# A change to a kernel

A Trainium2 kernel in raw Bass. Each change is traced through the code before it is run; then its result is given, and at the end why.

## The inputs

From the reference program:

~~~python
D_MODEL = 2048
BATCH = 1
SEQ = 256
DEPTH = 2
N_MIXERS = 4
WIDTH = D_MODEL
EPS = 1e-6
CONV_WIDTH = 31
HG_HEAD_DIM = 128
HG_HEADS = WIDTH // HG_HEAD_DIM
HG_CHUNK = 64
DA_HEAD_DIM = 128
DA_HEADS = WIDTH // (2 * DA_HEAD_DIM)
DA_V_DIM = 2 * DA_HEAD_DIM
ROPE_THETA = 500000.0
ROPE_DIM = DA_HEAD_DIM // 4
Q_BLOCK = 128
FN_GROUPS = 8
FN_GROUP_DIM = WIDTH // FN_GROUPS
N_CONV = len(range(0, DEPTH, N_MIXERS))
N_HGRN = len(range(1, DEPTH, N_MIXERS))
N_DIFF = len(range(2, DEPTH, N_MIXERS))
N_FNET = len(range(3, DEPTH, N_MIXERS))
DEPTH_2 = 1
NUM_MIXERS = 2
ATT_HEAD_DIM = 64
ATT_Q_HEADS = D_MODEL // ATT_HEAD_DIM
ATT_KV_HEADS = ATT_Q_HEADS // 8
ATT_GROUP = ATT_Q_HEADS // ATT_KV_HEADS
WINDOW = 128
ATT_BLOCK = WINDOW
ROPE_THETA_2 = 10000.0
QKV_WIDTH = (ATT_Q_HEADS + 2 * ATT_KV_HEADS) * ATT_HEAD_DIM
SSM_D_INNER = 2 * D_MODEL
SSM_HEAD_DIM = 64
SSM_HEADS = SSM_D_INNER // SSM_HEAD_DIM
SSM_GROUPS = 8
SSM_HEADS_PER_GROUP = SSM_HEADS // SSM_GROUPS
def setup_inputs(seed=0):
    out = dict(first_inputs(seed))
    for name, value in second_inputs(seed + 1).items():
        if name != "x":
            out[name + "_2"] = value
    return out
def setup_inputs(seed=0):
    import zlib
    import numpy as np
    out = dict(_drawn_inputs(seed))
    spreads = {}
    factors = {'conv_norm': 3.629,
     'conv_dw_b': 2.884,
     'conv_ln_g': 4.503,
     'conv_ln_b': 5.29,
     'hgrn_o_norm': 5.939,
     'mixer_norm_2': 8.0,
     'ffn_norm_2': 6.002,
     'attn_q_norm_2': 8.0,
     'attn_k_norm_2': 8.0,
     'attn_sinks_2': 41.104}
    for name, (base, spread) in spreads.items():
        noise = np.random.default_rng([zlib.crc32(name.encode()), seed]).standard_normal(out[name].shape)
        drawn = base * np.exp(spread * noise) if base else spread * noise
        out[name] = jnp.asarray(drawn.astype(out[name].dtype))
    for name, factor in factors.items():
        out[name] = (out[name] * factor).astype(out[name].dtype)
    return out
~~~

## The kernel

This version passes the check below. Parts that the changes do not touch are left out, as marked.

~~~python
from contextlib import ExitStack
import numpy as np
import concourse.bass as bass
from concourse import mybir
F32 = mybir.dt.float32
F32R = mybir.dt.float32r
I32 = mybir.dt.int32
ACT = mybir.ActivationFunctionType
ALU = mybir.AluOpType
AX = mybir.AxisListType
P = 128
D = 2048
S = 256
TB = S // P
KT = D // P
GC = 512
CK = 2
CPG = KT // CK
SLOTS = 4
EPS = 1e-6
TAPS = 31
PE_TAPS = 6
DVE_TAPS = TAPS - PE_TAPS
STEPS = DVE_TAPS + 1
ADD_STEP = 14
PAD = TAPS // 2
VP = S + 2 * PAD + 2
HPG = GC // P
HD = 64
QH = D // HD
KVH = QH // 8
D_FF = 5632
FKT = D_FF // P
FJ = D_FF // GC
FCH = FKT // CK
LEVELS = [64, 32, 16, 8, 4, 2, 1]
TWO_PI = 2 * np.pi
LN_MIN = 2.0 ** -64
(R_DWB, R_LNG, R_LNB, R_NORM0, R_NORM1, R_NORM2, R_NORM3, R_F0, R_F1, R_B0, R_B1) = range(TAPS, TAPS + 11)
ROWS = TAPS + 11
# ... lines 41 to 48 left out
        self.last = {k: i for i, (k, c) in enumerate(self.seq) if c == chunks - 1}
# ... lines 50 to 52 left out
    def pair(self, k):
        return (self.pair0 + k) % 2
    def base(self, j):
        return self.chunk0 + j * len(self.seq)
    def done(self, j, k):
        return self.base(j) + self.last[k] + 1
    def use(self, j, k):
        return self.uses0[self.pair(k)] + j * self.uses_per[self.pair(k)] + k // 2
    def end(self, k):
        return self.last[k] + 1
# ... lines 63 to 72 left out
def is_first(j):
    return isinstance(j, int) and j == 0
class Hooks(dict):
    def put(self, tick, step):
        self.setdefault(tick, []).append(step)
        return self
    def later(self, ticks):
        return Hooks({t - ticks: steps for t, steps in self.items() if t >= ticks})
    def with_(self, other):
        for t, steps in other.items():
            self.setdefault(t, []).extend(steps)
        return self
def build(nc, t, out):
    ph = phases()
    ctx = ExitStack()
    with ctx:
        def sb(stack, name, shape, dt=F32):
            return stack.enter_context(nc.sbuf_tensor(name, shape, dt))
        def sem(name):
            return ctx.enter_context(nc.semaphore(name))
# ... lines 93 to 96 left out
        h_hi = sb(ctx, "h_hi", [P, KT, S], F32R)
        h_lo = sb(ctx, "h_lo", [P, KT, S], F32R)
        fg = sb(ctx, "fg", [P, TB, GC])
        ident = sb(ctx, "ident", [P, P])
        feat = sb(ctx, "feat", [P, KT, ROWS])
# ... lines 102 to 122 left out
        y_lo = sb(conv_s, "y_lo", [P, KT, S], F32R)
        vpad = sb(conv_s, "vpad", [P, KT, VP])
        cy = sb(conv_s, "cy", [P, KT, S])
        szt = sb(conv_s, "szt", [P, KT, S])
        atok = sb(conv_s, "atok", [P, TB, GC])
        sg = sb(conv_s, "sg", [P, TB, GC])
        rows = cy[0:ROWS, 0:8, :].rearrange("p a b -> p (a b)")
        ln_std = sb(conv_s, "ln_std", [P, S])
        ln_rstd = sb(conv_s, "ln_rstd", [P, S])
        conv_s.close()
        hs = ExitStack()
        o_all = sb(hs, "o_all", [P, 4, TB, GC])
        qtok = sb(hs, "qtok", [P, TB, GC])
# ... lines 136 to 144 left out
        E = sb(hs, "E", [P, 2, 2, HPG, S])
        ST = sb(hs, "ST", [P, 2, HPG, 2, P])
# ... lines 147 to 160 left out
        PT = sb(yl2, "PT", [P, 2, 3 * P])
# ... lines 162 to 169 left out
        acc = ctx.enter_context(nc.psum_tensor("acc", [P, 2, TB, GC], F32))
        T = ctx.enter_context(nc.psum_tensor("T", [P, 4, 512], F32))
        T01 = T[:, 0:2, :]
        T23 = T[:, 2:4, :]
        raw_in = [sem(f"raw_in{s}") for s in range(SLOTS)]
        hi_ready, split_ready, chunk_used = sem("hi_ready"), sem("split_ready"), sem("chunk_used")
        pair_free = [sem("pair_free0"), sem("pair_free1")]
        small_in, table_in, x_in = sem("small_in"), sem("table_in"), [sem(f"x_in{k}") for k in range(4)]
        const_ready, feat_T, feat_ready = sem("const_ready"), sem("feat_T"), sem("feat_ready")
        lb_diff, lb_ready = sem("lb_diff"), sem("lb_ready")
        x_done = sem("x_done")
        n_sq, n_ms, n_std, n_rstd, n_T, n_hi, n_lo = (sem(f"norm_{s}") for s in ("sq", "ms", "std", "rstd", "T", "hi", "lo"))
        c_a, c_sg, c_v, c_T, c_pad, c_tap = (sem(f"conv_{s}") for s in ("a", "sg", "v", "T", "pad", "tap"))
        c_diag, c_sums = sem("conv_diag"), sem("conv_sums")
        c_z, c_zT, c_zc, c_mean, c_d, c_sq, c_var, c_std, c_n, c_act, c_g, c_hi, c_lo = (
# ... lines 185 to 195 left out
        def rounded(ap):
            return ap.bitcast(F32)
        def flat(ap):
            return ap.rearrange("p a b -> p (a b)")
        def group_columns(k):
            return slice(k * GC, (k + 1) * GC)
        def slots(base, i):
            return base + i, i % SLOTS, base * (16 // SLOTS) + 16 * (i // SLOTS + 1)
        block = ctx.enter_context(nc.Block())
        @block.sync
        def _(sp):
            for k in range(4):
                sp.dma_start(x[:, :, group_columns(k)], t["x"].rearrange("a (b p) d -> p (a b) d", p=P)[:, :, group_columns(k)]
                             ).then_inc(x_in[k], 16)
            def stream(name, j, source):
                base = ph[name].base(j)
                for i, (k, c) in enumerate(ph[name].seq):
                    n, slot, _ = slots(base, i)
                    W, col = source(k)
                    if not (isinstance(n, int) and n < SLOTS):
                        sp.wait_ge(split_ready, n - SLOTS + 1)
                    sp.dma_start(raw[:, slot, :, :], W[c * CK * P:(c + 1) * CK * P, bass.ds(col, GC)]
                                 .rearrange("(k p) n -> p k n", p=P)).then_inc(raw_in[slot], 16)
            W = t["conv_w_in"][0]
            ab = lambda j: stream("conv_ab", j, lambda k: (W, k * D + j * GC))
            ab(0)
            with sp.Fori(1, 4) as j:
                ab(j)
            stream("conv_z", 0, lambda k: (W, 2 * D + k * GC))
            stream("conv_out", 0, lambda k: (t["conv_w_out"][0], k * GC))
            with sp.Fori(0, 4) as j:
                stream("hgrn", j, lambda k: (t["hgrn_w_in"][0], k * D + j * GC))
            stream("hgrn_z", 0, lambda k: (t["hgrn_w_in"][0], 4 * D + k * GC))
            stream("hgrn_out", 0, lambda k: (t["hgrn_w_out"][0], k * GC))
            stream("kv_q", 0, lambda k: (t["attn_w_qkv_2"][0], (k - 1) * GC if k else D))
            stream("att_out", 0, lambda k: (t["attn_w_o_2"][0], k * GC))
            with sp.Fori(0, FJ) as j:
                stream("gate_up", j, lambda k: (t[("ffn_w_gate_2", "ffn_w_up_2")[k]][0], j * GC))
            stream("down", 0, lambda k: (t["ffn_w_down_2"][0], k * GC))
            for k in range(4):
                sp.wait_ge(out_ready, k + 1)
                sp.dma_start(out.rearrange("a (b p) d -> p (a b) d", p=P)[:, :, group_columns(k)],
                             x[:, :, group_columns(k)]).then_inc(out_done, 16)
            sp.wait_ge(out_done, 64)
        @block.gpsimd
        def _(pool):
            nc.gpsimd.memset(eps[:, :], EPS).then_inc(const_ready, 1)
            nc.gpsimd.memset(ones[:, :], 1.0 / D).then_inc(const_ready, 1)
            nc.gpsimd.memset(vpad[:, :, :], 0.0).then_inc(const_ready, 1)
        @block.tensor
        def _(pe):
            def transposes(dst, src, done):
                for q in range(4):
                    for tb in range(TB):
                        at = (q % 2) * S + tb * P
                        last = nc.tensor.transpose(dst[:, q // 2, at:at + P], src[:, tb, q * P:(q + 1) * P], ident[:, :])
                last.then_inc(done, 1)
            def stream(name, j, hi, lo, hooks=None, need=None):
                p = ph[name]
                base = p.base(j)
                for i, (k, c) in enumerate(p.seq):
                    n, slot, _ = slots(base, i)
                    if need is not None and k == 0:
                        need(c)
                    if c == 0 and not (isinstance(p.use(j, k), int) and p.use(j, k) == 0):
                        pe.wait_ge(pair_free[p.pair(k)], 2 * p.use(j, k))
                    pe.wait_ge(split_ready, n + 1)
                    for kk in range(CK):
                        for tb in range(TB):
                            kt = c * CK + kk
                            o, a = acc[:, p.pair(k), tb, :], slice(tb * P, (tb + 1) * P)
                            nc.tensor.matmul(o, hi[:, kt, a], w_hi[:, slot, kk, :], start=kt == 0, stop=False)
                            nc.tensor.matmul(o, hi[:, kt, a], w_lo[:, slot, kk, :], start=False, stop=False)
                            last = nc.tensor.matmul(o, lo[:, kt, a], w_hi[:, slot, kk, :], start=False,
                                                    stop=kt == p.chunks * CK - 1)
                    last.then_inc(chunk_used, 1)
                    for f in (hooks or {}).get(i, ()):
                        f()
            def x_turn(s, k, free=None):
                if s == 0:
                    pe.wait_ge(x_in[k], 16)
                else:
                    pe.wait_ge(x_done, 4 * (s - 1) + k + 1)
                if k and s:
                    pe.wait_ge(n_lo, 4 * s + k)
                elif k > 1:
                    pe.wait_ge(n_lo, k - 1)
                if free is not None:
                    pe.wait_ge(*free)
                transposes(T23 if s == 0 and k % 2 else T01, x[:, :, group_columns(k)], n_T)
            def x_turns(name, s, free):
                at = Hooks()
                for k in range(4):
                    at.put(ph[name].end(k) + (4 if ph[name].last[k] == ph[name].last.get(0, 0) + 2 else 2),
                           lambda k=k: x_turn(s, k, free if k == 0 else None))
                return at
            def normed(s):
                return lambda c: pe.wait_ge(n_lo, 4 * s + c // 2 + 1)
            pe.wait_ge(small_in, 16 * 11)
            for kt in range(KT):
                last = nc.tensor.transpose(T[:, 2 + kt // 8, (kt % 8) * ROWS:(kt % 8 + 1) * ROWS],
                                           rows[:, kt * P:(kt + 1) * P], ident[0:ROWS, 0:ROWS])
            last.then_inc(feat_T, 1)
            x_turn(0, 0)
            pe.wait_ge(feat_ready, 2)
            x_turn(0, 1)
            def v_turn(j):
                pe.wait_ge(c_v, j + 1)
                if not is_first(j):
                    pe.wait_ge(c_pad, 2 * j)
                transposes(T01, atok, c_T)
            def tap_sum(j, q):
                if q == 0:
                    pe.wait_ge(c_pad, 2 * (j + 1))
# ... lines 310 to 318 left out
            def tap_sums(j):
                at = Hooks()
                for q in range(4):
                    at.put(8 + 2 * q, lambda q=q: tap_sum(j, q))
                return at
            def ab(j):
                if is_first(j):
                    stream("conv_ab", j, h_hi, h_lo, Hooks().put(0, lambda: x_turn(0, 2)).put(1, lambda: x_turn(0, 3)), normed(0))
                else:
                    stream("conv_ab", j, h_hi, h_lo, tap_sums(j - 1).put(4, lambda: v_turn(j - 1)))
            ab(0)
            ab(1)
            with pe.Fori(2, 4) as j:
                ab(j)
            def z_turn(k):
                pe.wait_ge(c_z, k + 1)
                if k == 0:
                    pe.wait_ge(c_pad, 8)
                else:
                    pe.wait_ge(c_zc, 2 * k)
                transposes(T01, sg, c_zT)
            def mean(j):
                pe.wait_ge(c_tap, 4 * STEPS * (j + 1) if j == 3 else 4 * (3 * STEPS + ADD_STEP + 1))
                for kt in range(4 * j, 4 * j + 4):
                    last = nc.tensor.matmul(T[:, 2, 0:S], ones[:, :], cy[:, kt, :], start=kt == 0, stop=kt == KT - 1)
                if j == 3:
                    last.then_inc(c_mean, 1)
# ... lines 346 to 360 left out
            stream("conv_out", 0, y_hi, y_lo, x_turns("conv_out", 1, (c_zc, 8)), lambda c: pe.wait_ge(c_lo, c // 2 + 1))
            def turn(j, i, src):
                pe.wait_ge(g_raw, 4 * j + i + 1)
                if i == 2:
                    pe.wait_ge(g_act, 5 * j + 1)
                elif i == 0 and not is_first(j):
                    pe.wait_ge(g_o, 2 * j)
                transposes(T23 if i == 1 else T01, src, g_T)
# ... lines 369 to 390 left out
            def process(j):
                at = Hooks().put(0, lambda: turn(j, 0, qtok)).put(1, lambda: turn(j, 1, aftok)).put(3, lambda: turn(j, 2, abtok))
                for l in range(9):
                    at.put(10 + 2 * l, lambda l=l: level(j, l))
                return at.put(28, lambda: av(j))
            def qaai(j):
                if is_first(j):
                    stream("hgrn", j, h_hi, h_lo, x_turns("conv_out", 1, None).later(32), normed(1))
                else:
                    stream("hgrn", j, h_hi, h_lo, process(j - 1))
# ... lines 401 to 404 left out
            def gated_turn(k):
                pe.wait_ge(g_y, k + 1)
                if k:
                    pe.wait_ge(g_lo, 2 * k)
                transposes(T23, sz, g_yT)
# ... lines 410 to 415 left out
            def k_turn():
                pe.wait_ge(a_rp, 1)
                for h in range(KVH):
                    for tb in range(TB):
                        last = nc.tensor.transpose(T[:, h // 2, (h % 2) * S + tb * P:(h % 2) * S + tb * P + P],
                                                   kdup[:, tb, h, :, :].rearrange("p a b -> p (a b)"), ident[:, :])
                last.then_inc(a_T, 1)
            def q_turn(g):
                pe.wait_ge(a_rp, g + 2)
                pe.wait_ge(a_cp, 2)
                if g:
                    pe.wait_ge(a_ptc, 8 * g)
                transposes(T01, ar, a_T)
# ... lines 429 to 449 left out
            def mix_v(g, i):
                for h in (2 * i, 2 * i + 1):
# ... lines 452 to 455 left out
                    nc.tensor.matmul(o(1), PT[:, h % 2, P:2 * P], v(0), start=True, stop=False)
                    nc.tensor.matmul(o(1), PT[:, h % 2, 2 * P:3 * P], v(1), start=False, stop=True).then_inc(a_o, 1)
            def y_turn(g):
                pe.wait_ge(a_y, g + 1)
                transposes(T23, ay, a_yT)
# ... lines 461 to 474 left out
            def f_turn(j):
                pe.wait_ge(f_y, j + 1)
                if not is_first(j):
                    pe.wait_ge(f_l, 2 * j)
                transposes(T01, fg, f_T)
            def gu(j):
                if is_first(j):
                    stream("gate_up", j, h_hi, h_lo, x_turns("att_out", 3, None).later(32), normed(3))
                else:
                    stream("gate_up", j, h_hi, h_lo, Hooks().put(3, lambda: f_turn(j - 1)))
# ... lines 485 to 487 left out
                gu(j)
            stream("down", 0, f_hi, f_lo, Hooks().put(3, lambda: f_turn(FJ - 1)),
                   lambda c: pe.wait_ge(f_l, 2 * (c // 2 + 1)))
        @block.scalar
        def _(act):
            A = nc.scalar.activation
            for dst, src in ((ident[:, :], t["c_ident"]), (rows[R_NORM0:R_NORM0 + 1, :], t["conv_norm"]),
                             (rows[0:TAPS, :], t["conv_dw"][0]), (rows[R_DWB:R_DWB + 1, :], t["conv_dw_b"]),
                             (rows[R_LNG:R_LNG + 1, :], t["conv_ln_g"]), (rows[R_LNB:R_LNB + 1, :], t["conv_ln_b"]),
                             (rows[R_NORM1:R_NORM1 + 1, :], t["hgrn_norm"]),
                             (rows[R_NORM2:R_NORM2 + 1, :], t["mixer_norm_2"]), (rows[R_NORM3:R_NORM3 + 1, :], t["ffn_norm_2"]),
                             (rows[R_F0:R_F0 + 2, :], t["hgrn_lb_fwd"]), (rows[R_B0:R_B0 + 2, :], t["hgrn_lb_bwd"])):
                act.dma_start(dst, src).then_inc(small_in, 16)
            def tables():
                for dst, src in ((lmask[:, :, :], t["c_lmask"]), (wmask[:, :], t["c_wmask"]),
                                 (inv_freq[:, :], t["c_inv_freq"][0].partition_broadcast(P)),
                                 (onorm[:, :], t["hgrn_o_norm"][0].partition_broadcast(P)),
                                 (qkn[:, 0, :], t["attn_q_norm_2"][0].partition_broadcast(P)),
                                 (qkn[:, 1, :], t["attn_k_norm_2"][0].partition_broadcast(P)),
                                 (sinks[:, :], t["attn_sinks_2"][0].partition_broadcast(P)),
                                 (posi[:, :], t["positions_2"].rearrange("a (b p) -> p (a b)", p=P))):
                    act.dma_start(dst, src, allow_slow_non_contiguous=True).then_inc(table_in, 16)
            def stream(name, j, hooks=None):
                base = ph[name].base(j)
                for i in range(len(ph[name].seq)):
                    n, slot, loads = slots(base, i)
                    act.wait_ge(raw_in[slot], loads)
                    if not (isinstance(n, int) and n < SLOTS):
                        act.wait_ge(chunk_used, n - SLOTS + 1)
                    A(w_hi[:, slot, :, :], raw[:, slot, :, :], ACT.Copy).then_inc(hi_ready, 1)
                    for f in (hooks or {}).get(i, ()):
                        f()
            def evacuate(name, j, k, norm, dst, func=ACT.Copy, done=None):
                act.wait_ge(n_rstd, norm + 1)
                act.wait_ge(chunk_used, ph[name].done(j, k))
                for tb in range(TB):
                    A(dst[:, tb, :], acc[:, ph[name].pair(k), tb, :], func, scale=rs[:, norm, tb:tb + 1]).then_inc(pair_free[ph[name].pair(k)], 1)
                nc.scalar.drain().then_inc(done, 1)
            def x_hi(s, k):
                act.wait_ge(n_T, 4 * s + k + 1)
                bank = 2 * (k % 2) if s == 0 else 0
                for q in range(4):
                    kt = 4 * k + q
                    last = A(h_hi[:, kt, :], T[:, bank + q // 2, (q % 2) * S:(q % 2 + 1) * S], ACT.Copy,
                             scale=feat[:, kt, R_NORM0 + s:R_NORM0 + s + 1])
                last.then_inc(n_hi, 1)
            def x_squares(s, k):
                if s == 0:
                    act.wait_ge(x_in[k], 16)
                else:
                    act.wait_ge(x_done, 4 * (s - 1) + k + 1)
                nc.scalar.drain()
                for tb in range(TB):
                    last = A(fg[:, tb, :], x[:, tb, group_columns(k)], ACT.Square, accum_out=ssq[:, tb, k:k + 1])
                last.then_inc(n_sq, 1)
            def x_std(s):
                if s == 0:
                    act.wait_ge(const_ready, 3)
                act.wait_ge(n_ms, s + 1)
                A(rms[:, 1, :], rms[:, 0, :], ACT.Sqrt, scale=1.0 / D, bias=eps[:, 0:1]).then_inc(n_std, 1)
            def x_norm(name, s):
                at = Hooks()
                for k in range(4):
                    e = ph[name].end(k)
                    at.put(e + 3, lambda k=k: x_squares(s, k)).put(e + 4, lambda k=k: x_hi(s, k))
                return at.put(ph[name].end(3) + 5, lambda: x_std(s))
            act.wait_ge(feat_T, 1)
            for b in range(2):
                A(feat[:, 8 * b:8 * b + 8, :].rearrange("p a b -> p (a b)"), T[:, 2 + b, 0:8 * ROWS], ACT.Copy).then_inc(feat_ready, 1)
            act.wait_ge(feat_ready, 2)
            def bounds_out():
                act.wait_ge(lb_diff, 2)
                for d in range(2):
                    A(lbt[:, d, 1, :], lbt[:, d, 0, :], ACT.Sigmoid, scale=-1.0)
                    A(lbt[:, d, 0, :], lbt[:, d, 0, :], ACT.Sigmoid).then_inc(lb_ready, 1)
            def pad_copy(j):
                act.wait_ge(c_T, j + 1)
                for b in range(2):
                    A(vpad[:, bass.ds(4 * j + 2 * b, 2), PAD:PAD + S], T[:, b, :].rearrange("p (a b) -> p a b", a=2),
                      ACT.Copy).then_inc(c_pad, 1)
            def diagonals(j, q):
                if q >= 2 or not is_first(j):
                    act.wait_ge(c_sums, 4 * j + q - 1)
                for i in range(PE_TAPS):
                    last = A(diag[:, q % 2, i, :], ident[:, :], ACT.Copy,
                             scale=flat(feat[:, bass.ds(4 * j + q, 1), DVE_TAPS + i:DVE_TAPS + i + 1]))
                last.then_inc(c_diag, 1)
            def v_steps(j):
                at = Hooks().put(2, lambda: b_out(j)).put(6, lambda: pad_copy(j))
                for q, tick in enumerate((4, 7, 10, 12)):
                    at.put(tick, lambda q=q: diagonals(j, q))
                return at
            def a_out(j):
                if not is_first(j):
                    act.wait_ge(c_T, j)
                evacuate("conv_ab", j, 0, 0, atok, ACT.Copy, c_a)
            def b_out(j):
                evacuate("conv_ab", j, 1, 0, sg, ACT.Sigmoid, c_sg)
            def ab(j):
                at = Hooks()
                if is_first(j):
                    for k in range(4):
                        at.put(k, lambda k=k: x_hi(0, k)).put(4 + k // 2, lambda k=k: x_squares(0, k))
                    at.put(6, lambda: x_std(0)).put(7, tables).put(12, bounds_out)
                else:
                    at = v_steps(j - 1)
                stream("conv_ab", j, at.put(10, lambda: a_out(j)))
            ab(0)
            ab(1)
            with act.Fori(2, 4) as j:
                ab(j)
            def z_out(k):
                if k:
                    act.wait_ge(c_zT, k)
                evacuate("conv_z", 0, k, 0, sg, ACT.Silu, c_z)
            def z_copy(k):
                act.wait_ge(c_zT, k + 1)
                for b in range(2):
                    A(szt[:, 4 * k + 2 * b:4 * k + 2 * b + 2, :].rearrange("p a b -> p (a b)"), T[:, b, :],
                      ACT.Copy).then_inc(c_zc, 1)
            at = v_steps(3)
            for k in range(3):
                at.put(8 * k + 10, lambda k=k: z_out(k)).put(8 * k + 15, lambda k=k: z_copy(k))
            stream("conv_z", 0, at)
            def layer_norm():
                z_out(3)
                z_copy(3)
                for q in range(4):
                    act.wait_ge(c_d, q + 1)
                    if q >= 2:
                        act.wait_ge(c_var, q - 1)
                    A(flat((atok, sg)[q % 2]), flat(cy[:, 4 * q:4 * q + 4, :]), ACT.Square).then_inc(c_sq, 1)
                act.wait_ge(c_var, 4)
                A(ln_std[:, :], T[:, 3, 0:S], ACT.Sqrt, bias=eps[:, 0:1]).then_inc(c_std, 1)
# ... lines 622 to 624 left out
            def ln_act(q):
                act.wait_ge(c_n, q + 1)
                for kt in range(4 * q, 4 * q + 4):
                    last = A(cy[:, kt, :], cy[:, kt, :], ACT.Silu, scale=feat[:, kt, R_LNG:R_LNG + 1], bias=feat[:, kt, R_LNB:R_LNB + 1])
                last.then_inc(c_act, 1)
            def ln_hi(q):
                act.wait_ge(c_g, q + 1)
                A(y_hi[:, 4 * q:4 * q + 4, :], cy[:, 4 * q:4 * q + 4, :], ACT.Copy).then_inc(c_hi, 1)
            at = Hooks().put(3, layer_norm).put(4, lambda: ln_hi(1)).put(4, lambda: ln_act(2)).put(5, lambda: ln_hi(2))
            at.put(5, lambda: ln_act(3)).put(6, lambda: ln_hi(3))
            stream("conv_out", 0, at.with_(x_norm("conv_out", 1)))
            def raw_out(j, k, dst):
                if not is_first(j):
                    if k < 3:
                        act.wait_ge(g_T, 3 * (j - 1) + k + 1)
                    else:
                        act.wait_ge(g_av, j)
                evacuate("hgrn", j, k, 1, dst, ACT.Copy, g_raw)
            def q_copy(j):
                act.wait_ge(g_T, 3 * j + 1)
                if not is_first(j):
                    act.wait_ge(g_mm, 9 * j)
                A(flat(qT[:, :, :]), flat(T01), ACT.Copy).then_inc(g_act, 1)
# ... lines 648 to 655 left out
            def ln(j, d):
                act.wait_ge(g_aff, 2 * j + d + 1)
                s = Bc[:, :, :] if d == 0 else E[:, 1, 0, :, :]
                A(flat(s), flat(s), ACT.Ln).then_inc(g_act, 1)
            def exp(j, l):
                act.wait_ge(g_D, 8 * j + max(l, 1))
                e = E[:, l % 2, :, :, :].rearrange("p a b c -> p (a b c)")
                A(e, e, ACT.Exp).then_inc(g_E, 1)
            def take(j, l):
                act.wait_ge(g_mm, 9 * j + l + 1)
                if l == 0 and not is_first(j):
                    act.wait_ge(g_av, j)
                A(ST[:, l, :, :, :].rearrange("p a b c -> p (a b c)"), flat(T01), ACT.Copy).then_inc(g_S, 1)
            def o_out(j):
                act.wait_ge(g_av, j + 1)
                A(flat(E[:, 1, 0, :, :]), flat(T01), ACT.Copy).then_inc(g_o, 1)
                A(flat(E[:, 1, 1, :, :]), flat(T01), ACT.Square).then_inc(g_o, 1)
            def o_std(j):
                act.wait_ge(g_ss, j + 1)
                A(ssh[:, 1, :], ssh[:, 0, :], ACT.Sqrt, scale=1.0 / P, bias=eps[:, 0:1]).then_inc(g_std, 1)
# ... lines 676 to 683 left out
            def qaai(j):
                at = x_norm("conv_out", 1).later(32) if is_first(j) else Hooks().put(0, lambda: raw_out(j - 1, 3, vtok)).with_(process(j - 1))
                for k, dst in enumerate((qtok, aftok, abtok)):
                    at.put(8 * k + 10, lambda k=k, dst=dst: raw_out(j, k, dst))
                stream("hgrn", j, at)
# ... lines 689 to 692 left out
            def hz_out(k):
                if k:
                    act.wait_ge(g_yT, k)
                evacuate("hgrn_z", 0, k, 1, sz, ACT.Silu, g_z)
            def hz_hi(k):
                act.wait_ge(g_yT, k + 1)
                for b in range(2):
                    A(flat(y_hi[:, 4 * k + 2 * b:4 * k + 2 * b + 2, :]), T[:, 2 + b, :], ACT.Copy).then_inc(g_hi, 1)
# ... lines 701 to 704 left out
            def sines():
                act.wait_ge(a_ang, 1)
                A(cs[:, 0, :, :].rearrange("p a b -> p (a b)"), ang[:, 0, :, :].rearrange("p a b -> p (a b)"), ACT.Sin)
                A(cs[:, 1, :, :].rearrange("p a b -> p (a b)"), ang[:, 1, :, :].rearrange("p a b -> p (a b)"), ACT.Sin).then_inc(a_cs, 1)
# ... lines 709 to 716 left out
            def q_std(g):
                act.wait_ge(a_ss, g + 2)
                w = 2 * KVH if g < 0 else 16
                A(ast[:, 1, 0:w], ast[:, 0, 0:w], ACT.Sqrt, scale=1.0 / HD, bias=eps[:, 0:1]).then_inc(a_std, 1)
            def qk_copy(g):
                act.wait_ge(a_T, g + 2)
                dst = kT if g < 0 else aqT
                for b in range(2):
                    A(flat(dst[:, 2 * b:2 * b + 2, :]), T[:, b, :], ACT.Copy).then_inc(a_cp, 1)
# ... lines 726 to 734 left out
            def p_copy(g, i):
                for h in (2 * i, 2 * i + 1):
                    act.wait_ge(a_pt, 8 * g + h + 1)
                    if 8 * g + h >= 2:
                        act.wait_ge(a_o, 8 * g + h - 1)
                    A(PT[:, h % 2, :], T[:, h % 2, 0:3 * P], ACT.Copy).then_inc(a_ptc, 1)
            def y_out_hi(g):
                act.wait_ge(a_yT, g + 1)
                for b in range(2):
                    A(flat(y_hi[:, 4 * g + 2 * b:4 * g + 2 * b + 2, :]), T[:, 2 + b, :], ACT.Copy).then_inc(a_hi, 1)
# ... lines 745 to 763 left out
            def g_out(j):
                if not is_first(j):
                    act.wait_ge(f_T, j)
                evacuate("gate_up", j, 0, 3, fg, ACT.Silu, f_g)
            def f_hi_out(j):
                act.wait_ge(f_T, j + 1)
                for b in range(2):
                    A(f_hi[:, bass.ds(4 * j + 2 * b, 2), :], T[:, b, :].rearrange("p (a b) -> p a b", a=2),
                      ACT.Copy).then_inc(f_h, 1)
            def gu(j):
                at = x_norm("att_out", 3).later(32) if is_first(j) else Hooks().put(5, lambda: f_hi_out(j - 1))
                stream("gate_up", j, at.put(10, lambda: g_out(j)))
# ... lines 776 to 781 left out
        def _(dve):
            V = nc.vector
            TT = nc.vector.tensor_tensor
            STT = nc.vector.scalar_tensor_tensor
            def settle():
                return nc.vector.drain()
            def stream(name, j, hooks=None):
                base = ph[name].base(j)
                for i in range(len(ph[name].seq)):
                    n, slot, _ = slots(base, i)
                    dve.wait_ge(hi_ready, n + 1)
                    TT(w_lo[:, slot, :, :], raw[:, slot, :, :], rounded(w_hi[:, slot, :, :]), ALU.subtract).then_inc(split_ready, 1)
                    for f in (hooks or {}).get(i, ()):
                        f()
            def low(dst, src, hi, done):
                TT(dst, src, rounded(hi), ALU.subtract).then_inc(done, 1)
            def x_lo(s, k):
                dve.wait_ge(n_hi, 4 * s + k + 1)
                bank = 2 * (k % 2) if s == 0 else 0
                for q in range(4):
                    kt = 4 * k + q
                    last = STT(out=h_lo[:, kt, :], in0=T[:, bank + q // 2, (q % 2) * S:(q % 2 + 1) * S],
                               scalar=feat[:, kt, R_NORM0 + s:R_NORM0 + s + 1], in1=rounded(h_hi[:, kt, :]),
                               op0=ALU.mult, op1=ALU.subtract)
                last.then_inc(n_lo, 1)
            def residual(name, k):
                dve.wait_ge(chunk_used, ph[name].done(0, k))
                for tb in range(TB):
                    TT(x[:, tb, group_columns(k)], acc[:, ph[name].pair(k), tb, :], x[:, tb, group_columns(k)],
                       ALU.add).then_inc(pair_free[ph[name].pair(k)], 1)
                settle().then_inc(out_ready if name == "down" else x_done, 1)
            def x_sums(s):
                dve.wait_ge(n_sq, 4 * (s + 1))
                V.tensor_reduce(rms[:, 0, :], ssq[:, :, :], AX.X, ALU.add).then_inc(n_ms, 1)
            def x_rstd(s):
                dve.wait_ge(n_std, s + 1)
                V.reciprocal(rs[:, s, :], rms[:, 1, :]).then_inc(n_rstd, 1)
            def x_norm(name, s):
                at = Hooks()
                for k in range(4):
                    e = ph[name].end(k)
                    at.put(e + 2, lambda k=k: residual(name, k)).put(e + 5, lambda k=k: x_lo(s, k))
                return at.put(ph[name].end(3) + 4, lambda: x_sums(s)).put(ph[name].end(3) + 6, lambda: x_rstd(s))
            def v_out(j):
                dve.wait_ge(c_a, j + 1)
                dve.wait_ge(c_sg, j + 1)
                TT(atok[:, :, :], atok[:, :, :], sg[:, :, :], ALU.mult).then_inc(c_v, 1)
            def taps(j, part, parts):
                n = 4 * STEPS
                for i in range(part * n // parts, (part + 1) * n // parts):
                    step, q = i // 4, i % 4
                    kt = bass.ds(4 * j + q, 1)
                    y = flat(cy[:, kt, :])
                    if i == 0:
                        dve.wait_ge(c_pad, 2 * (j + 1))
                    elif step:
                        dve.wait_ge(c_tap, j * n + i - 3)
                    if step == ADD_STEP:
                        dve.wait_ge(c_sums, 4 * j + 2 * (q // 2) + 2)
                        TT(y, y, T[:, 2 + q // 2, (q % 2) * S:(q % 2 + 1) * S], ALU.add).then_inc(c_tap, 1)
                        continue
                    tap = step - (step > ADD_STEP)
                    v = flat(vpad[:, kt, tap:tap + S])
                    w = flat(feat[:, kt, tap:tap + 1])
                    if step == 0:
                        V.tensor_scalar(y, v, w, flat(feat[:, kt, R_DWB:R_DWB + 1]), ALU.mult, ALU.add).then_inc(c_tap, 1)
                    else:
                        STT(out=y, in0=v, scalar=w, in1=y, op0=ALU.mult, op1=ALU.add).then_inc(c_tap, 1)
            def bounds_in():
                for d, (r0, r1) in enumerate(((R_F0, R_F1), (R_B0, R_B1))):
                    TT(lbt[:, d, 0, :], feat[:, :, r1], feat[:, :, r0], ALU.subtract).then_inc(lb_diff, 1)
            def ab(j, oldest):
                at = Hooks()
                if is_first(j):
                    for k in range(4):
                        at.put(k, lambda k=k: x_lo(0, k))
                    at.put(5, lambda: x_sums(0)).put(6, lambda: x_rstd(0)).put(8, bounds_in)
                else:
                    at.put(3, lambda: v_out(j - 1))
                    for c in range(8):
                        if not oldest:
                            at.put(c, lambda c=c: taps(j - 2, 8 + c, 16))
                        at.put(8 + c, lambda c=c: taps(j - 1, c, 16))
                stream("conv_ab", j, at)
            dve.wait_ge(feat_ready, 2)
            ab(0, False)
            ab(1, True)
            with dve.Fori(2, 4) as j:
                ab(j, False)
            at = Hooks().put(3, lambda: v_out(3))
            for c in range(8):
# ... lines 873 to 876 left out
            def block_of(q):
                return cy[:, 4 * q:4 * q + 4, :]
# ... lines 879 to 892 left out
            def ln_gate(q):
                dve.wait_ge(c_zc, 8)
                dve.wait_ge(c_act, q + 1)
                TT(block_of(q), block_of(q), szt[:, 4 * q:4 * q + 4, :], ALU.mult).then_inc(c_g, 1)
            def ln_lo(q):
                dve.wait_ge(c_hi, q + 1)
                low(y_lo[:, 4 * q:4 * q + 4, :], block_of(q), y_hi[:, 4 * q:4 * q + 4, :], c_lo)
# ... lines 900 to 904 left out
            def affine(j, d):
# ... lines 906 to 914 left out
                s = s[:, :, :].rearrange("p a b -> p (a b)")
                V.tensor_scalar(s, s, LN_MIN, None, ALU.max).then_inc(g_aff, 1)
            def scans(j):
                dve.wait_ge(g_act, 5 * j + 5)
# ... lines 919 to 924 left out
            def halves(a, c):
                v = a.rearrange("p h (b two c) -> p (h b) two c", two=2, c=c)
                return v[:, :, 0, :], v[:, :, 1, :]
            def bounds(c):
                n = HPG * S // (2 * c)
                f = halves(Bc[:, :, :], c)[0][:, :, c - 1:c]
                b = halves(Xc[:, :, :], c)[1][:, :, 0:1]
                return f.to_broadcast([P, n, c]), b.to_broadcast([P, n, c])
            def width(l):
                return P if l == 0 else LEVELS[l - 2]
# ... lines 935 to 970 left out
            def o_norm(j):
                dve.wait_ge(g_o, 2 * (j + 1))
                V.tensor_reduce(ssh[:, 0, :], E[:, 1, 1, :, :].rearrange("p a (b c) -> p (a b) c", c=P), AX.X, ALU.add).then_inc(g_ss, 1)
# ... lines 974 to 992 left out
            def qaai(j):
                stream("hgrn", j, x_norm("conv_out", 1).later(32) if is_first(j) else process(j - 1))
# ... lines 995 to 998 left out
            def gate(k):
                dve.wait_ge(g_on, k + 1)
                dve.wait_ge(g_z, k + 1)
                TT(sz[:, :, :], sz[:, :, :], o_all[:, k, :, :], ALU.mult).then_inc(g_y, 1)
            def z_lo(k):
                for b in range(2):
                    dve.wait_ge(g_hi, 2 * k + b + 1)
                    kk = slice(4 * k + 2 * b, 4 * k + 2 * b + 2)
                    low(flat(hy_lo[:, kk, :]), T[:, 2 + b, :], flat(y_hi[:, kk, :]), g_lo)
# ... lines 1008 to 1050 left out
            def sums(g):
                dve.wait_ge(a_sq, g + 2)
                nh = KVH if g < 0 else 8
                V.tensor_reduce(ast[:, 0, 0:TB * nh].rearrange("p (a b) -> p a b", a=TB),
                                asq[:, :, 0:nh * HD].rearrange("p a (b c) -> p a b c", c=HD), AX.X, ALU.add).then_inc(a_ss, 1)
# ... lines 1056 to 1115 left out
            def y_low(g):
                for b in range(2):
                    dve.wait_ge(a_hi, 2 * g + b + 1)
                    kk = slice(4 * g + 2 * b, 4 * g + 2 * b + 2)
                    low(flat(hy_lo[:, kk, :]), T[:, 2 + b, :], flat(y_hi[:, kk, :]), a_lo)
# ... lines 1121 to 1138 left out
            def f_lo_out(j):
                for b in range(2):
                    dve.wait_ge(f_h, 2 * j + b + 1)
                    kk = bass.ds(4 * j + 2 * b, 2)
                    low(f_lo[:, kk, :], T[:, b, :].rearrange("p (a b) -> p a b", a=2), f_hi[:, kk, :], f_l)
            def gu(j):
                stream("gate_up", j, x_norm("att_out", 3).later(32) if is_first(j) else
                       Hooks().put(2, lambda: u_out(j - 1)).put(6, lambda: f_lo_out(j - 1)))
# ... lines 1147 to 1154 left out
            residual("down", 3)
def constants():
    i = np.arange(P)
    levels = np.stack([((i[:, None] // (2 * c)) == (i[None] // (2 * c))) & ((i[:, None] // c) != (i[None] // c))
                       for c in LEVELS], 1).astype(np.int32)
    q, k = i[:, None], i[None]
    allowed = np.concatenate([k <= q, k > q, k <= q], 1)
    wmask = np.where(allowed, 0.0, -1e30).astype(np.float32)
    inv = (np.float32(10000.0) ** (-np.arange(0, HD, 2, dtype=np.float32) / np.float32(HD))).astype(np.float32)
    return {"c_ident": np.eye(P, dtype=np.float32), "c_lmask": levels, "c_wmask": wmask, "c_inv_freq": inv[None]}
_INS = ["x", "conv_norm", "conv_w_in", "conv_dw", "conv_dw_b", "conv_ln_g", "conv_ln_b", "conv_w_out", "hgrn_norm",
        "hgrn_w_in", "hgrn_lb_fwd", "hgrn_lb_bwd", "hgrn_o_norm", "hgrn_w_out", "positions_2", "mixer_norm_2",
        "ffn_norm_2", "attn_w_qkv_2", "attn_q_norm_2", "attn_k_norm_2", "attn_sinks_2", "attn_w_o_2", "ffn_w_gate_2",
        "ffn_w_up_2", "ffn_w_down_2"]
def kernel(**inputs):
    import concourse.bacc as _bacc
    from concourse.bass_utils import run_bass_kernel_spmd as _run
    nc = _bacc.Bacc("TRN2", target_bir_lowering=False, num_devices=1)
    arrays, handles = {}, {}
    given = {name: np.ascontiguousarray(inputs[name]) for name in _INS} | constants()
    for name, a in given.items():
        arrays[f"in_{name}_dram"] = a
        handles[name] = nc.dram_tensor(f"in_{name}_dram", a.shape, mybir.dt.from_np(a.dtype), kind="ExternalInput").ap()
    out = nc.dram_tensor("out_0_dram", (1, S, D), F32, kind="ExternalOutput").ap()
    build(nc, handles, out)
    r = _run(nc, [arrays], core_ids=[0])
    return r.results[0]["out_0_dram"]
~~~

## The check

Each version is built for the chip and then run in the instruction-level simulator with its race detector on. The run must end, and the outputs must be finite and agree with the reference within bounds. A version can fail by a data race, a semaphore race, a deadlock, NaN or inf, wrong values, a read of memory that it has not written, or a refusal by the build. The simulator fills memory that was never written with NaN and refuses most reads of bytes that still belong to an earlier tile.

## Change 1, to the kernel above

~~~diff
--- before.py
+++ after.py
@@ -126,7 +126,7 @@
         szt = sb(conv_s, "szt", [P, KT, S])
         atok = sb(conv_s, "atok", [P, TB, GC])
         sg = sb(conv_s, "sg", [P, TB, GC])
-        rows = cy[0:ROWS, 0:8, :].rearrange("p a b -> p (a b)")
+        xT = szt
         ln_std = sb(conv_s, "ln_std", [P, S])
         ln_rstd = sb(conv_s, "ln_rstd", [P, S])
         conv_s.close()
@@ -175,7 +175,7 @@
         hi_ready, split_ready, chunk_used = sem("hi_ready"), sem("split_ready"), sem("chunk_used")
         pair_free = [sem("pair_free0"), sem("pair_free1")]
         small_in, table_in, x_in = sem("small_in"), sem("table_in"), [sem(f"x_in{k}") for k in range(4)]
-        const_ready, feat_T, feat_ready = sem("const_ready"), sem("feat_T"), sem("feat_ready")
+        const_ready, feat_in, xT_in = sem("const_ready"), sem("feat_in"), [sem(f"xT_in{k}") for k in range(4)]
         lb_diff, lb_ready = sem("lb_diff"), sem("lb_ready")
         x_done = sem("x_done")
         n_sq, n_ms, n_std, n_rstd, n_T, n_hi, n_lo = (sem(f"norm_{s}") for s in ("sq", "ms", "std", "rstd", "T", "hi", "lo"))
@@ -204,12 +204,16 @@
         block = ctx.enter_context(nc.Block())
         @block.sync
         def _(sp):
-            for k in range(4):
+            def turned_in(k):
+                sp.dma_start(xT[:, 4 * k:4 * k + 4, :], t["x_turned"][:, 4 * k:4 * k + 4, :]).then_inc(xT_in[k], 16)
+            def x_rows_in(k):
                 sp.dma_start(x[:, :, group_columns(k)], t["x"].rearrange("a (b p) d -> p (a b) d", p=P)[:, :, group_columns(k)]
                              ).then_inc(x_in[k], 16)
-            def stream(name, j, source):
+            def stream(name, j, source, hooks=None):
                 base = ph[name].base(j)
                 for i, (k, c) in enumerate(ph[name].seq):
+                    for f in (hooks or {}).get(i, ()):
+                        f()
                     n, slot, _ = slots(base, i)
                     W, col = source(k)
                     if not (isinstance(n, int) and n < SLOTS):
@@ -217,7 +221,12 @@
                     sp.dma_start(raw[:, slot, :, :], W[c * CK * P:(c + 1) * CK * P, bass.ds(col, GC)]
                                  .rearrange("(k p) n -> p k n", p=P)).then_inc(raw_in[slot], 16)
             W = t["conv_w_in"][0]
-            ab = lambda j: stream("conv_ab", j, lambda k: (W, k * D + j * GC))
+            def ab(j):
+                at = Hooks()
+                if is_first(j):
+                    for k in range(4):
+                        at.put(k, lambda k=k: turned_in(k)).put(4, lambda k=k: x_rows_in(k))
+                stream("conv_ab", j, lambda k: (W, k * D + j * GC), at)
             ab(0)
             with sp.Fori(1, 4) as j:
                 ab(j)
@@ -272,17 +281,12 @@
                     for f in (hooks or {}).get(i, ()):
                         f()
             def x_turn(s, k, free=None):
-                if s == 0:
-                    pe.wait_ge(x_in[k], 16)
-                else:
-                    pe.wait_ge(x_done, 4 * (s - 1) + k + 1)
-                if k and s:
+                pe.wait_ge(x_done, 4 * (s - 1) + k + 1)
+                if k:
                     pe.wait_ge(n_lo, 4 * s + k)
-                elif k > 1:
-                    pe.wait_ge(n_lo, k - 1)
                 if free is not None:
                     pe.wait_ge(*free)
-                transposes(T23 if s == 0 and k % 2 else T01, x[:, :, group_columns(k)], n_T)
+                transposes(T01, x[:, :, group_columns(k)], n_T)
             def x_turns(name, s, free):
                 at = Hooks()
                 for k in range(4):
@@ -291,15 +295,9 @@
                 return at
             def normed(s):
                 return lambda c: pe.wait_ge(n_lo, 4 * s + c // 2 + 1)
-            pe.wait_ge(small_in, 16 * 11)
-            for kt in range(KT):
-                last = nc.tensor.transpose(T[:, 2 + kt // 8, (kt % 8) * ROWS:(kt % 8 + 1) * ROWS],
-                                           rows[:, kt * P:(kt + 1) * P], ident[0:ROWS, 0:ROWS])
-            last.then_inc(feat_T, 1)
-            x_turn(0, 0)
-            pe.wait_ge(feat_ready, 2)
-            x_turn(0, 1)
             def v_turn(j):
+                if is_first(j):
+                    pe.wait_ge(small_in, 16)
                 pe.wait_ge(c_v, j + 1)
                 if not is_first(j):
                     pe.wait_ge(c_pad, 2 * j)
@@ -323,7 +321,7 @@
                 return at
             def ab(j):
                 if is_first(j):
-                    stream("conv_ab", j, h_hi, h_lo, Hooks().put(0, lambda: x_turn(0, 2)).put(1, lambda: x_turn(0, 3)), normed(0))
+                    stream("conv_ab", j, h_hi, h_lo, None, normed(0))
                 else:
                     stream("conv_ab", j, h_hi, h_lo, tap_sums(j - 1).put(4, lambda: v_turn(j - 1)))
             ab(0)
@@ -491,13 +489,8 @@
         @block.scalar
         def _(act):
             A = nc.scalar.activation
-            for dst, src in ((ident[:, :], t["c_ident"]), (rows[R_NORM0:R_NORM0 + 1, :], t["conv_norm"]),
-                             (rows[0:TAPS, :], t["conv_dw"][0]), (rows[R_DWB:R_DWB + 1, :], t["conv_dw_b"]),
-                             (rows[R_LNG:R_LNG + 1, :], t["conv_ln_g"]), (rows[R_LNB:R_LNB + 1, :], t["conv_ln_b"]),
-                             (rows[R_NORM1:R_NORM1 + 1, :], t["hgrn_norm"]),
-                             (rows[R_NORM2:R_NORM2 + 1, :], t["mixer_norm_2"]), (rows[R_NORM3:R_NORM3 + 1, :], t["ffn_norm_2"]),
-                             (rows[R_F0:R_F0 + 2, :], t["hgrn_lb_fwd"]), (rows[R_B0:R_B0 + 2, :], t["hgrn_lb_bwd"])):
-                act.dma_start(dst, src).then_inc(small_in, 16)
+            act.dma_start(feat[:, :, :], t["features"]).then_inc(feat_in, 16)
+            act.dma_start(ident[:, :], t["c_ident"]).then_inc(small_in, 16)
             def tables():
                 for dst, src in ((lmask[:, :, :], t["c_lmask"]), (wmask[:, :], t["c_wmask"]),
                                  (inv_freq[:, :], t["c_inv_freq"][0].partition_broadcast(P)),
@@ -524,12 +517,14 @@
                     A(dst[:, tb, :], acc[:, ph[name].pair(k), tb, :], func, scale=rs[:, norm, tb:tb + 1]).then_inc(pair_free[ph[name].pair(k)], 1)
                 nc.scalar.drain().then_inc(done, 1)
             def x_hi(s, k):
-                act.wait_ge(n_T, 4 * s + k + 1)
-                bank = 2 * (k % 2) if s == 0 else 0
+                if s == 0:
+                    act.wait_ge(xT_in[k], 16)
+                else:
+                    act.wait_ge(n_T, 4 * (s - 1) + k + 1)
                 for q in range(4):
                     kt = 4 * k + q
-                    last = A(h_hi[:, kt, :], T[:, bank + q // 2, (q % 2) * S:(q % 2 + 1) * S], ACT.Copy,
-                             scale=feat[:, kt, R_NORM0 + s:R_NORM0 + s + 1])
+                    src = xT[:, kt, :] if s == 0 else T[:, q // 2, (q % 2) * S:(q % 2 + 1) * S]
+                    last = A(h_hi[:, kt, :], src, ACT.Copy, scale=feat[:, kt, R_NORM0 + s:R_NORM0 + s + 1])
                 last.then_inc(n_hi, 1)
             def x_squares(s, k):
                 if s == 0:
@@ -541,8 +536,6 @@
                     last = A(fg[:, tb, :], x[:, tb, group_columns(k)], ACT.Square, accum_out=ssq[:, tb, k:k + 1])
                 last.then_inc(n_sq, 1)
             def x_std(s):
-                if s == 0:
-                    act.wait_ge(const_ready, 3)
                 act.wait_ge(n_ms, s + 1)
                 A(rms[:, 1, :], rms[:, 0, :], ACT.Sqrt, scale=1.0 / D, bias=eps[:, 0:1]).then_inc(n_std, 1)
             def x_norm(name, s):
@@ -551,10 +544,7 @@
                     e = ph[name].end(k)
                     at.put(e + 3, lambda k=k: x_squares(s, k)).put(e + 4, lambda k=k: x_hi(s, k))
                 return at.put(ph[name].end(3) + 5, lambda: x_std(s))
-            act.wait_ge(feat_T, 1)
-            for b in range(2):
-                A(feat[:, 8 * b:8 * b + 8, :].rearrange("p a b -> p (a b)"), T[:, 2 + b, 0:8 * ROWS], ACT.Copy).then_inc(feat_ready, 1)
-            act.wait_ge(feat_ready, 2)
+            act.wait_ge(feat_in, 16)
             def bounds_out():
                 act.wait_ge(lb_diff, 2)
                 for d in range(2):
@@ -587,8 +577,9 @@
                 at = Hooks()
                 if is_first(j):
                     for k in range(4):
-                        at.put(k, lambda k=k: x_hi(0, k)).put(4 + k // 2, lambda k=k: x_squares(0, k))
-                    at.put(6, lambda: x_std(0)).put(7, tables).put(12, bounds_out)
+                        at.put(k, lambda k=k: x_hi(0, k)).put(6 + k // 2, lambda k=k: x_squares(0, k))
+                    at.put(8, lambda: x_std(0)).put(9, tables).put(12, bounds_out)
+                    act.wait_ge(const_ready, 3)
                 else:
                     at = v_steps(j - 1)
                 stream("conv_ab", j, at.put(10, lambda: a_out(j)))
@@ -797,10 +788,10 @@
                 TT(dst, src, rounded(hi), ALU.subtract).then_inc(done, 1)
             def x_lo(s, k):
                 dve.wait_ge(n_hi, 4 * s + k + 1)
-                bank = 2 * (k % 2) if s == 0 else 0
                 for q in range(4):
                     kt = 4 * k + q
-                    last = STT(out=h_lo[:, kt, :], in0=T[:, bank + q // 2, (q % 2) * S:(q % 2 + 1) * S],
+                    src = xT[:, kt, :] if s == 0 else T[:, q // 2, (q % 2) * S:(q % 2 + 1) * S]
+                    last = STT(out=h_lo[:, kt, :], in0=src,
                                scalar=feat[:, kt, R_NORM0 + s:R_NORM0 + s + 1], in1=rounded(h_hi[:, kt, :]),
                                op0=ALU.mult, op1=ALU.subtract)
                 last.then_inc(n_lo, 1)
@@ -855,7 +846,7 @@
                 if is_first(j):
                     for k in range(4):
                         at.put(k, lambda k=k: x_lo(0, k))
-                    at.put(5, lambda: x_sums(0)).put(6, lambda: x_rstd(0)).put(8, bounds_in)
+                    at.put(7, lambda: x_sums(0)).put(8, lambda: x_rstd(0)).put(9, bounds_in)
                 else:
                     at.put(3, lambda: v_out(j - 1))
                     for c in range(8):
@@ -863,7 +854,7 @@
                             at.put(c, lambda c=c: taps(j - 2, 8 + c, 16))
                         at.put(8 + c, lambda c=c: taps(j - 1, c, 16))
                 stream("conv_ab", j, at)
-            dve.wait_ge(feat_ready, 2)
+            dve.wait_ge(feat_in, 16)
             ab(0, False)
             ab(1, True)
             with dve.Fori(2, 4) as j:
@@ -1162,16 +1153,22 @@
     wmask = np.where(allowed, 0.0, -1e30).astype(np.float32)
     inv = (np.float32(10000.0) ** (-np.arange(0, HD, 2, dtype=np.float32) / np.float32(HD))).astype(np.float32)
     return {"c_ident": np.eye(P, dtype=np.float32), "c_lmask": levels, "c_wmask": wmask, "c_inv_freq": inv[None]}
-_INS = ["x", "conv_norm", "conv_w_in", "conv_dw", "conv_dw_b", "conv_ln_g", "conv_ln_b", "conv_w_out", "hgrn_norm",
-        "hgrn_w_in", "hgrn_lb_fwd", "hgrn_lb_bwd", "hgrn_o_norm", "hgrn_w_out", "positions_2", "mixer_norm_2",
-        "ffn_norm_2", "attn_w_qkv_2", "attn_q_norm_2", "attn_k_norm_2", "attn_sinks_2", "attn_w_o_2", "ffn_w_gate_2",
+_INS = ["x", "conv_w_in", "conv_w_out", "hgrn_w_in", "hgrn_o_norm", "hgrn_w_out", "positions_2",
+        "attn_w_qkv_2", "attn_q_norm_2", "attn_k_norm_2", "attn_sinks_2", "attn_w_o_2", "ffn_w_gate_2",
         "ffn_w_up_2", "ffn_w_down_2"]
+_ROWS = ["conv_dw", "conv_dw_b", "conv_ln_g", "conv_ln_b", "conv_norm", "hgrn_norm", "mixer_norm_2", "ffn_norm_2",
+         "hgrn_lb_fwd", "hgrn_lb_bwd"]
+def turned(a):
+    return np.ascontiguousarray(a.reshape(a.shape[0], KT, P).transpose(2, 1, 0))
+def laid_out(inputs):
+    rows = np.concatenate([np.asarray(inputs[name]).reshape(-1, D) for name in _ROWS])
+    return {"features": turned(rows), "x_turned": turned(np.asarray(inputs["x"])[0])}
 def kernel(**inputs):
     import concourse.bacc as _bacc
     from concourse.bass_utils import run_bass_kernel_spmd as _run
     nc = _bacc.Bacc("TRN2", target_bir_lowering=False, num_devices=1)
     arrays, handles = {}, {}
-    given = {name: np.ascontiguousarray(inputs[name]) for name in _INS} | constants()
+    given = {name: np.ascontiguousarray(inputs[name]) for name in _INS} | laid_out(inputs) | constants()
     for name, a in given.items():
         arrays[f"in_{name}_dram"] = a
         handles[name] = nc.dram_tensor(f"in_{name}_dram", a.shape, mybir.dt.from_np(a.dtype), kind="ExternalInput").ap()
~~~

### Trace

1. Hunks in order.
- `rows` (a view of `cy`) goes; `xT = szt` is a second name for [P, 16, 256] fp32.
- Semaphores `feat_T` and `feat_ready` go; `feat_in` and `xT_in[0..3]` come.
- sync: x columns move to tick 4 of `ab(0)`; four `x_turned` pieces go out at ticks 0..3; `stream` gains hooks, run before each chunk's wait.
- tensor: `x_turn` serves only s >= 1 on T01; the feature transposes, two x turns and `small_in >= 176` go; `v_turn(0)` gains `small_in >= 16`.
- scalar: eleven loads become `feat` (`feat_in`) and `ident` (`small_in`); `x_hi` reads `xT` for s = 0; the `n_T` count is rebased; squares, std and tables move two ticks later; `const_ready` is waited at the head of `ab(0)`; the `feat_T` wait becomes `feat_in`.
- vector: `x_lo` reads `xT`; sums, rstd and bounds move to ticks 7, 8, 9; the wait is `feat_in`.
- host: `_ROWS`, `turned`, `laid_out`.

2. Host layout. Row order is conv_dw (0..30), dw_b 31, ln_g 32, ln_b 33, conv_norm 34, hgrn_norm 35, mixer_norm_2 36, ffn_norm_2 37, fwd 38-39, bwd 40-41. The tuple `R_DWB, R_LNG, R_LNB, R_NORM0..3, R_F0, R_F1, R_B0, R_B1` over `range(31, 42)` agrees. `turned(rows)`: (42, 2048) to (42, 16, 128) to (128, 16, 42), the shape of `feat`. `turned(x[0])`: (256, 16, 128) to (128, 16, 256), element [p, kt, s] = x[s, kt*128+p]. The old turn put token tb*128+p at column tb*128+p of kt = 4k+q, so values match.

3. Does `xT` have its bytes before the reads? `x_hi(0, k)` waits `xT_in[k] >= 16`, and kt runs 4k..4k+3, exactly what `turned_in(k)` loads. Vector's `x_lo(0, k)` waits `n_hi >= k+1`, raised by the last of scalar's four copies, which itself followed the `xT_in[k]` wait. Closed. Each k has its own semaphore, so no shared-count mixing.

4. Does anything overwrite `szt` too early? Its printed writer is `z_copy(0)` in `conv_z`, after `c_zT`, which the tensor engine raises only after passing `normed(0)`'s `n_lo >= 4`. All `x_lo` reads are therefore over. Closed.

5. Progress in `ab(0)`. sync issues chunks 0..3 with the turned pieces, then x columns before chunk 4's `split_ready >= 1`. scalar ticks 0..3 have no `chunk_used` wait; vector ticks 0..3 give `n_lo` 1..4; the tensor engine's chunk 6 wants `n_lo >= 4`, available. scalar tick 6 and 7 do squares, `n_sq` = 4 after tick 7. vector tick 7 `x_sums` wants `n_sq >= 4`; its own split of chunk 7 needs `hi_ready >= 8`, raised before scalar's hook. scalar tick 8 wants `n_ms >= 1`, supplied by vector tick 7. vector tick 8 wants `n_std >= 1`, supplied by scalar's tick 8 hook, which follows `hi_ready` 9. scalar tick 10 `a_out` wants `n_rstd >= 1`: supplied. tick 12 wants `lb_diff` 2 from vector tick 9. No cycle.

6. `n_T` counts. It is now raised only by `x_turn(s >= 1)`. With s = 1, k = 0, scalar waits 4*0+0+1 = 1; s = 3, k = 3 waits 12, the twelfth turn if s = 2 also turns four times. Consistent with the rebased formula. `n_hi` and `n_lo` still count s = 0, and their formulas are kept.

7. x rows. `x_squares(0, k)` waits `x_in[k]`. Vector first touches x in `residual("conv_out", ...)`, long after `n_sq >= 4`, so the loads are ordered before it. The `x_std` wait for `eps` is replaced by `const_ready >= 3` earlier on scalar; that also covers the `vpad` memset before `pad_copy`. Closed.

8. Operands. `STT` now has two SBUF tensor inputs, both starting at partition 0, with a [P, 1] fp32 scalar: same quadrant, so the hang condition of the Trainium skill's "VectorE: DVE Perf Modes" does not arise. Scalar reads fp32 SBUF and writes float32r as before.

9. The removed waits. `small_in >= 176` stood before the tensor engine's first transposes, and scalar waited `feat_T`, raised by those transposes. So scalar formerly knew `ident` had landed. Who reads `ident` now? The tensor engine in `v_turn(0)`, after `small_in >= 16`; later transposes follow it. And scalar: `diagonals(j, q)` does `A(diag[:, q % 2, i, :], ident[:, :], ACT.Copy, ...)`. Does scalar have any `small_in` wait? None is printed: it waits `feat_in >= 16`, which belongs to the other DMA.

10. Can another chain supply it? `ab(1)` on scalar uses `v_steps(0)`: tick 2 `b_out(0)`, tick 4 `diagonals(0, 0)`, tick 6 `pad_copy(0)`, tick 7 `diagonals(0, 1)`. At tick 4, q = 0 and `is_first(0)`, so the `c_sums` wait is skipped. If `conv_ab` has 16 chunks per pass, as the tap hooks 8+c and `a_out` at 10 indicate, tick 4 is n = 20, with `chunk_used >= 17`. That proves only the tensor engine's tick 0 of `ab(1)`. Its `small_in` wait sits in `v_turn(0)`, hook of tick 4, after chunk 20 is multiplied, and chunk 20 needs scalar's own w_hi of n = 20. `b_out(0)` waits `n_rstd >= 1` and `chunk_used` of the finished pass 0, also before `v_turn(0)`. Scalar reaches knowledge of `small_in` only at tick 6 through `c_T >= 1`. The six copies of `diagonals(0, 0)` therefore read `ident` with nothing ordering them after the load.

11. Does issuing both loads from scalar's own queue order them? `ident` is issued after `feat`, so even a FIFO would not help. "DMA: Bandwidth & Descriptors" in the Trainium skill states that completion is not FIFO per issuing engine and that the completion semaphore is the ordering an author has. `raw_in` and `x_in` are loads of sync and say nothing of it. Vector never waits `small_in` either, so its increments carry no such knowledge. Tick 7's `diagonals(0, 1)` comes after `c_T` and is ordered; only q = 0 of j = 0 is open.

12. Would it show as values? The load is 64 KiB, issued at the start, and the read comes after some twenty chunks, so the bytes have almost surely landed; numbers would be right. A detector that goes by semaphores sees a DMA write and a scalar read of `ident` unordered.

13. Left-out lines: `tap_sum`, `phases` and others are partly unseen; `diagonals`, `v_steps` and scalar's head are printed, so the finding does not lean on them.

14. Weighing: layout, counts, progress and the aliasing of `szt` hold. The one fault is the lost order between the `ident` load and `diagonals(0, 0)`, present on every schedule since no wait precedes it. The forecast is a data race on `ident`.

Verdict before the run: it fails with a data race (chance of passing: 10 in 100).

### Result

The version failed with a data race.

~~~text
RaceCondition: Single-core race (core 0)
READ(ident) without proper synchronization with prior op WRITE(ident) that updates small_in to 16, but this READ only waited on small_in >= 0. The prior op is SDMA packets on HWDGE queue of Activation (qActDynamicHW) engines 0,1,2,3,4,5,6,7,8,9,10,11,12,13,14,15 (#1 on engine 0).
Prior Instruction I-9196 : ACT DMACopy out=[dt.float32@ident_set:[[128, 128], [1, 128]]] in=[dt.float32@in_c_ident_dram_set:[[128, 128], [1, 128]]] queue=qActDynamicHW mode=Copy oob_is_err=True cce_op=AluOpType.bypass single_packet=False ant_dge_precooked=True  update:S[small_in]+=16
Current Instruction I-9319 : ACT Activation out=[dt.float32@diag_set:[[1536, 128], [1, 128]]] in=[dt.float32@ident_set:[[128, 128], [1, 128]], 0, dt.float32@feat_set+25:[[672, 128], [1, 1]], 0] func=ActivationFunctionType.Copy 
~~~

## Trying a fix

Steps 9 to 11 found this fault. The prior op I-9196 is the `ident` load that raises `small_in` to 16; the read I-9319 is a `diagonals(0, 0)` copy into `diag`, which had only `small_in >= 0`. Scalar needs its own wait there, the first place where it reads `ident`.

~~~diff
--- before.py
+++ after.py
@@ -557,4 +557,6 @@
                       ACT.Copy).then_inc(c_pad, 1)
             def diagonals(j, q):
+                if q == 0 and is_first(j):
+                    act.wait_ge(small_in, 16)
                 if q >= 2 or not is_first(j):
                     act.wait_ge(c_sums, 4 * j + q - 1)
~~~

`ab(1)` builds `v_steps(0)` with a plain integer, so the new wait stands before the first six copies, and every later copy follows it on scalar. Only the `ident` load raises `small_in`, once by 16, and scalar issued it at its head without a wait, so no cycle or count changes. The remaining risk is a second race on `xT` or `x` that the first message hid, perhaps in left-out lines; the printed chains hold. Chance of passing: 90 in 100.

The patched version passed the check.

The run confirms that the named race is gone and that no second one stood behind it in the simulator; the patched version was not run on a chip. The patch cures the fault: scalar now waits for the full increment before its first read of `ident`. It keeps the whole change and gives up only the freedom to start those six copies before the load lands. The printed code shows no other place to mend.

## Why change 1 failed

The deciding rule is from the Trainium skill's "DMA: Bandwidth & Descriptors": only the full completion semaphore means that the data has landed. Before the change, the tensor engine's wait for all eleven loads, passed on by `feat_T`, protected these reads. On a chip nothing orders the read either. The load is issued some twenty chunks ahead, so stale bytes are possible but improbable; not run.

The trace in hindsight. The forecast of the race was right. Steps 9 to 11 decided it and name the exact pair.

Step 1 is false in "two x turns ... go": four go, the two direct calls plus `x_turn(0, 2)` and `x_turn(0, 3)` in the hooks. Step 11 is false in "so its increments carry no such knowledge": vector's `taps` waits `c_pad`, which follows `c_T` and thus `small_in`; its increments up to tick 4 carry none, which is enough for tick 4.

Step 10's 16 chunks per pass rests on the left-out `phases`, though KT / CK = 8 for each of two k supports it. Step 6 assumed four unseen turns for s = 2. The patched version's pass supports steps 2 to 7 in the simulator. Step 12's right values were not tested apart from the race.

To carry over. When a change replaces a start-up chain by direct loads, list every engine that reads each loaded constant, and check that each one is ordered after that load before its first read, for instance by a wait on that load's own semaphore, directly or through another engine.
